# A change to a kernel

A Trainium2 kernel in Tile for eight cores. Each change is traced through the code before it is run; then its result is given, and at the end why.

## The inputs

From the reference program:

~~~python
D_MODEL = 1024
BATCH = 1
SEQ = 512
DEPTH = 2
CHUNK = 64
EPS = 1e-6
A_HEADS = 4
A_WIDTH = D_MODEL
A_HEAD_DIM = A_WIDTH // A_HEADS
CONV_WIDTH = 4
B_HEADS = 8
B_WIDTH = D_MODEL
B_HEAD_DIM = B_WIDTH // B_HEADS
SB_BLOCK = 128
POOL_WINDOWS = (2, 4, 8, 16)
C_GROUPS = len(POOL_WINDOWS)
C_WIDTH = 2 * D_MODEL
C_GROUP_DIM = C_WIDTH // C_GROUPS
N_EVEN = (DEPTH + 1) // 2
N_ODD = DEPTH // 2
EVEN_SPLITS = [A_WIDTH] * 5 + [A_HEADS] * 2 + [B_WIDTH] * 4
EVEN_IN = sum(EVEN_SPLITS)
EVEN_OUT = A_WIDTH + B_WIDTH
ODD_IN = 2 * C_WIDTH
kernel_name = "hybrid_mlstm_stickbreak_pool_trunk"
_drawn_inputs = setup_float32
def setup_float32(seed: int = 0) -> dict:
    key = jax.random.key(0)
    ks = jax.random.split(key, 14)
    f32 = jnp.float32
    x = jax.random.normal(ks[0], (BATCH, SEQ, D_MODEL), f32)
    pre_norm_g = 1.0 + 0.02 * jax.random.normal(ks[1], (DEPTH, D_MODEL), f32)
    post_norm_g = 1.0 + 0.02 * jax.random.normal(ks[2], (DEPTH, D_MODEL), f32)
    w_in_ab = jax.random.normal(ks[3], (N_EVEN, D_MODEL, EVEN_IN), f32) * D_MODEL ** -0.5
    conv_qk = jax.random.normal(ks[4], (N_EVEN, CONV_WIDTH, 2 * A_WIDTH), f32) * CONV_WIDTH ** -0.5
    bias_i = 0.1 * jax.random.normal(ks[5], (N_EVEN, A_HEADS), f32)
    bias_f = 3.0 + 3.0 * jax.random.uniform(ks[6], (N_EVEN, A_HEADS), f32)
    head_norm_g = 1.0 + 0.02 * jax.random.normal(ks[7], (N_EVEN, A_WIDTH), f32)
    w_out_ab = jax.random.normal(ks[8], (N_EVEN, EVEN_OUT, D_MODEL), f32) * EVEN_OUT ** -0.5
    w_in_c = jax.random.normal(ks[9], (N_ODD, D_MODEL, ODD_IN), f32) * D_MODEL ** -0.5
    pool_w = jax.random.normal(ks[10], (N_ODD, C_GROUPS, C_GROUP_DIM, C_GROUP_DIM), f32) * C_GROUP_DIM ** -0.5
    pool_scale = 1.0 + 0.1 * jax.random.normal(ks[11], (N_ODD, C_WIDTH), f32)
    w_out_c = jax.random.normal(ks[12], (N_ODD, C_WIDTH, D_MODEL), f32) * C_WIDTH ** -0.5
    return {"x": x, "pre_norm_g": pre_norm_g, "post_norm_g": post_norm_g,
            "w_in_ab": w_in_ab, "conv_qk": conv_qk, "bias_i": bias_i, "bias_f": bias_f,
            "head_norm_g": head_norm_g, "w_out_ab": w_out_ab,
            "w_in_c": w_in_c, "pool_w": pool_w, "pool_scale": pool_scale, "w_out_c": w_out_c}
def setup_float32(seed=0):
    import zlib
    import numpy as np
    out = dict(_drawn_inputs(seed))
    spreads = {}
    factors = {'post_norm_g': 2.75, 'bias_i': 8.0, 'head_norm_g': 4.288}
    for name, (base, spread) in spreads.items():
        noise = np.random.default_rng([zlib.crc32(name.encode()), seed]).standard_normal(out[name].shape)
        drawn = base * np.exp(spread * noise) if base else spread * noise
        out[name] = __import__('jax').numpy.asarray(drawn.astype(out[name].dtype))
    for name, factor in factors.items():
        out[name] = (out[name] * factor).astype(out[name].dtype)
    return out
def setup_inputs():
    return {k: jnp.asarray(v).astype(jnp.bfloat16) for k, v in setup_float32(0).items()}
~~~

## The kernel

This version passes the check below.

~~~python
import numpy as np
import ml_dtypes
import concourse.bass as bass
from concourse import mybir
F32 = mybir.dt.float32
BF16 = mybir.dt.bfloat16
AF = mybir.ActivationFunctionType
OP = mybir.AluOpType
ET = mybir.EngineType
GROUPS = [list(range(8))]
EPS = 1e-6
def input_shard_spec():
    return {}
def _tables():
    p = np.arange(128)
    ident = (p[:, None] == p[None, :]).astype(np.float32)
    tri = (p[:, None] <= p[None, :]).astype(np.float32)
    negstrict = -(p[:, None] > p[None, :]).astype(np.float32)
    negones = -np.ones((128, 128), np.float32)
    ones = np.ones((128, 128), np.float32)
    pair = ((p[:, None] % 32) == (p[None, :] % 32)).astype(np.float32)
    cb = np.concatenate([ident, negstrict, negones], 1)
    cf = np.concatenate([ident, tri, ones, pair], 1)
    t = np.arange(512)
    q, tt = p // 32, p % 32
    tok = lambda i, r: (r + q) * 64 + i * 32 + tt
    pool = np.zeros((4, 3, 128, 2, 128), np.float32)
    for g, w in enumerate((2, 4, 8, 16)):
        cnt = np.minimum(t + 1, w)
        d = t[None, :] - t[:, None]
        full = ((d >= 0) & (d < w)) / cnt[None, :] - (d == 0)
        for b in range(2):
            for i in range(2):
                pool[g, b, :, i, :] = full[tok(0, 4 * b)][:, tok(i, 4 * b)]
        pool[g, 2, :, 0, :] = full[tok(1, 0)][:, tok(1, 0)]
        pool[g, 2, :, 1, :] = full[tok(1, 0)][:, tok(0, 1)]
    pool = np.ascontiguousarray(np.transpose(pool, (0, 2, 1, 3, 4)).reshape(4, 128, 768))
    bf = ml_dtypes.bfloat16
    return cb.astype(bf), cf, pool.astype(bf)
def kernel(tc, ins, outs):
    nc = tc.nc
    out = outs[0]
    x = ins["x"]
    cb_np, cf_np, pool_np = _tables()
    cb_d = nc.inline_tensor(cb_np, name="cb_tab")
    cf_d = nc.inline_tensor(cf_np, name="cf_tab")
    pool_d = nc.inline_tensor(pool_np, name="pool_tab")
    pid = nc.partition_id()
    p4 = pid % 4
    with (
        tc.sbuf_pool(name="const", bufs=1) as cp,
        tc.sbuf_pool(name="wts", bufs=1) as wp,
        tc.psum_pool(name="ps", bufs=8) as pp,
        tc.manual_schedule(engines={ET.PE, ET.Activation, ET.DVE, ET.Pool, ET.SP}),
    ):
        def psum(dtype=F32, name="ps"):
            n = 512 if dtype == F32 else 1024
            return pp.tile([128, n], dtype, tag="ps", name=name)
        cb = cp.tile([128, 3 * 128], BF16, name="cb")
        cf = cp.tile([128, 4 * 128], F32, name="cf")
        ident = cb[:, 0:128]
        negstrict = cb[:, 128:256]
        negones = cb[:, 256:384]
        identf = cf[:, 0:128]
        trif = cf[:, 128:256]
        onesf = cf[:, 256:384]
        pairf = cf[:, 384:512]
        poolT = cp.tile([128, 3, 2, 128], BF16, name="poolT")
        rows_g = cp.tile([8, 128], BF16, name="rows_g")
        rows_c = cp.tile([16, 128], BF16, name="rows_c")
        rows_p = cp.tile([2, 128], BF16, name="rows_p")
        colg = cp.tile([128, 8], F32, name="colg")
        colc = cp.tile([128, 16], F32, name="colc")
        epst = cp.tile([128, 1], F32, name="epst")
        xown = cp.tile([128, 2, 256], BF16, name="xown")
        gvec = cp.tile([128, 3, 256], BF16, name="gvec")
        gate_b = cp.tile([128, 2], BF16, name="gate_b")
        hng = cp.tile([128, 256], BF16, name="hng")
        gT = cp.tile([128, 8, 2, 64], BF16, name="gT")
        h1T = cp.tile([128, 2, 8, 32], BF16, name="h1T")
        g2T = [cp.tile([128, 8, 64], BF16, name="g2T%d" % i) for i in range(2)]
        x2 = cp.tile([128, 2, 256], BF16, name="x2")
        rec1 = cp.tile([128, 8, 2, 64], BF16, name="rec1")
        rec2 = [cp.tile([128, 8, 256], BF16, name="rec2%d" % i) for i in range(2)]
        rec3 = [cp.tile([128, 8, 64], BF16, name="rec3%d" % i) for i in range(2)]
        rec4 = [cp.tile([128, 8, 256], BF16, name="rec4%d" % i) for i in range(2)]
        w_out0 = wp.tile([128, 16, 1024], BF16, name="w_out0")
        w_out1 = wp.tile([128, 16, 1024], BF16, name="w_out1")
        wpc = wp.tile([128, 8, 512], BF16, name="wpc")
        wzc = wp.tile([128, 8, 256], BF16, name="wzc")
        poolw = wp.tile([128, 4, 256], BF16, name="poolw")
        w_in_r = ins["w_in_ab"][0, :, :].rearrange("(j p) c -> p j c", p=128)
        arm = tc.tile_pool(name="arm", bufs=1)
        sp = arm.__enter__()
        hT = sp.tile([128, 8, 512], BF16, name="hT")
        xt = wp.tile([128, 4, 1024], BF16, name="xt")
        W = sp.tile([128, 8, 5, 256], BF16, name="W")
        Wv = sp.tile([128, 8, 264], BF16, name="Wv")
        def load_x(b):
            nc.sync.dma_start(out=xt[:, b, :], in_=x[0, b * 128:(b + 1) * 128, :])
        def warm(pool, func):
            t = pool.tile([128, 1], F32, tag="warm", bufs=1, name="warm")
            nc.scalar.activation(t[:], epst[:], func)
        idle = cp.tile([128, 512], BF16, name="idle")
        def keep_clock(n):
            ps = psum()
            for _ in range(n):
                nc.tensor.matmul(ps[:], lhsT=idle[:, 0:128], rhs=idle[:], start=True, stop=True)
        nc.vector.memset(idle[:], 0.0)
        keep_clock(5)
        nc.vector.memset(epst[:], EPS)
        mhalf = cp.tile([128, 1], F32, name="mhalf")
        nc.vector.memset(mhalf[:], -0.5)
        nc.scalar.dma_start(out=rows_g[:], in_=ins["pre_norm_g"][0, :].rearrange("(j p) -> j p", p=128))
        nc.sync.dma_start(out=ident, in_=cb_d[:, 0:128])
        load_x(0)
        load_x(1)
        seg0 = p4 * 256 + (pid // 4) * 5128
        nc.sync.dma_start(out=Wv[:, :, 256:264], in_=w_in_r[:, :, 5120:5128])
        nc.sync.dma_start(out=Wv[:, :, 0:256], in_=w_in_r[:, :, bass.ds(seg0 + 2048, 256)])
        load_x(2)
        load_x(3)
        for seg in (1, 0, 3):
            nc.sync.dma_start(out=W[:, :, seg, :], in_=w_in_r[:, :, bass.ds(seg0 + seg * 1024, 256)])
        nc.gpsimd.dma_start(out=cb[:, 128:384], in_=cb_d[:, 128:384])
        warm(cp, AF.Softplus)
        cctx = tc.collective(
            replica_groups=GROUPS, sems=7,
            shared_outs=[rec1[:], rec2[0][:], rec2[1][:], rec3[0][:], rec3[1][:], rec4[0][:], rec4[1][:]])
        cc = cctx.__enter__()
        def inv_sqrt(dst, src, add):
            nc.gpsimd.tensor_scalar(dst, src, add, None, OP.add)
            nc.gpsimd.tensor_tensor(dst, dst, mhalf[:, 0:1], OP.pow)
        def load_w(dst, src, k0, k1):
            nc.sync.dma_start(out=dst[:, k0:k1, :], in_=src[0, k0 * 128:k1 * 128, :].rearrange("(k p) c -> p k c", p=128))
        def fold_t(j):
            tp = psum(BF16)
            for e in range(2):
                for c in range(4):
                    o = (e * 4 + c) * 128
                    nc.tensor.transpose(tp[:, o:o + 128], wpc[:, j + e, c * 128:(c + 1) * 128], ident)
            dstv = wpT[:, :, j * 128:(j + 2) * 128].rearrange("p c (e d) -> p e c d", e=2)
            srcv = tp[:].rearrange("p (e c d) -> p e c d", e=2, c=4)
            if j % 4:
                nc.vector.tensor_copy(dstv, srcv)
            else:
                nc.scalar.copy(dstv, srcv)
        def load_late():
            nc.gpsimd.dma_start(out=poolT[:], in_=pool_d[bass.ds(pid // 2, 1), :, :].rearrange("o p f -> p (o f)"))
            nc.sync.dma_start(out=wpc[:], in_=ins["w_in_c"][0, :, bass.ds((pid // 2) * 512, 512)].rearrange("(j p) c -> p j c", p=128))
            nc.sync.dma_start(out=poolw[:], in_=ins["pool_w"][0, bass.ds(pid // 2, 1), :, bass.ds((pid % 2) * 256, 256)].rearrange("o (j p) c -> p (o j) c", p=128))
            nc.sync.dma_start(out=rows_p[:], in_=ins["pool_scale"][0, bass.ds(pid * 256, 256)].rearrange("(j p) -> j p", p=128))
            for k in range(0, 16, 4):
                load_w(w_out0, ins["w_out_ab"], k, k + 4)
            for q in range(4):
                sl = slice(32 * q, 32 * q + 32)
                cs = slice(256 * q, 256 * q + 256)
                nc.sync.dma_start(out=xown[sl, :, :], in_=x[0, bass.ds(pid * 64, 64), cs].rearrange("(i t) c -> t i c", i=2))
                nc.sync.dma_start(out=gvec[sl, 0:2, :], in_=ins["post_norm_g"][:, cs].partition_broadcast(32))
                nc.sync.dma_start(out=gvec[sl, 2, :], in_=ins["pre_norm_g"][1, cs].partition_broadcast(32))
            nc.sync.dma_start(out=wzc[:], in_=ins["w_in_c"][0, :, bass.ds(pid * 256 + 2048, 256)].rearrange("(j p) c -> p j c", p=128))
        class Start:
            def __init__(self, sp):
                self.sp = sp
                self.tp = [None] * 4
                self.r = sp.tile([128, 4], F32, name="r")
                self.rb = sp.tile([128, 2, 4, 128], BF16, tag="rb", bufs=1, name="rb")
                self.rh = sp.tile([128, 2, 4], BF16, name="rh2")
                self.rbc = sp.tile([128, 512], F32, name="rbc")
            def cols(self):
                rp = psum(BF16)
                nc.tensor.transpose(rp[:, 0:8], rows_g[:], ident[0:8, 0:8])
                nc.vector.tensor_copy(colg[:], rp[:, 0:8])
            def square(self, b):
                junk = self.sp.tile([128, 1024], BF16, tag="junk", bufs=1, name="junk")
                ss = self.sp.tile([128, 1], F32, tag="ss", bufs=4, name="ss")
                nc.scalar.activation(junk[:], xt[:, b, :], AF.Square, scale=1.0 / 32, accum_out=ss[:])
                return ss
            def recip(self, b, q):
                inv_sqrt(self.r[:, b:b + 1], q[:], EPS)
            def trans(self, b):
                tp = psum(BF16)
                for j in range(8):
                    nc.tensor.transpose(tp[:, j * 128:(j + 1) * 128], xt[:, b, j * 128:(j + 1) * 128], ident)
                self.tp[b] = tp
            def evac(self, b):
                nc.vector.tensor_tensor(
                    hT[:, :, b * 128:(b + 1) * 128], self.tp[b][:].rearrange("p (j t) -> p j t", j=8),
                    colg[:].unsqueeze(2).broadcast_to([128, 8, 128]), OP.mult)
            def row_sb(self):
                nc.vector.tensor_copy(self.rh[:, 0, :], self.r[:])
                nc.vector.tensor_tensor(self.rh[:, 1, :], self.r[:], self.rh[:, 0, :], OP.subtract)
                nc.vector.tensor_copy(self.rb[:, 0, :, :], self.rh[:, 0, :].unsqueeze(2).broadcast_to([128, 4, 128]))
                nc.vector.tensor_copy(self.rb[:, 1, :, :], self.rh[:, 1, :].unsqueeze(2).broadcast_to([128, 4, 128]))
            def row(self):
                ps = psum()
                for b in range(4):
                    for e in range(2):
                        nc.tensor.matmul(ps[:, b * 128:(b + 1) * 128], lhsT=self.rb[:, e, b, :], rhs=ident,
                                         start=(e == 0), stop=(e == 1))
                nc.scalar.copy(self.rbc[:], ps[:])
            def run(self, vproj):
                self.cols()
                keep_clock(2)
                q = [None] * 4
                for b in range(2):
                    self.trans(b)
                    q[b] = self.square(b)
                    self.evac(b)
                    self.recip(b, q[b])
                keep_clock(4)
                q[2] = self.square(2)
                q[3] = self.square(3)
                vproj(0)
                self.trans(2)
                self.evac(2)
                self.recip(2, q[2])
                vproj(1)
                self.trans(3)
                self.evac(3)
                self.recip(3, q[3])
                self.row_sb()
                vproj(2)
                vproj(3)
                self.row()
        def proj_fm(seg, cblk):
            ps = psum()
            for j in range(8):
                nc.tensor.matmul(ps[:], lhsT=W[:, j, seg, cblk * 128:(cblk + 1) * 128], rhs=hT[:, j, :], start=(j == 0), stop=(j == 7))
            return ps
        def branch_a(sp):
            nc.sync.dma_start(out=W[:, :, 4, :], in_=w_in_r[:, :, bass.ds(p4 * 256 + 4096, 256)])
            nc.gpsimd.dma_start(
                out=rows_c[:],
                in_=ins["conv_qk"][0, :, :].rearrange("k (w r) -> (k w) r", w=2)[:, bass.ds(p4 * 256, 256)].rearrange("m (j p) -> m j p", p=128))
            nc.gpsimd.dma_start(out=gate_b[:, 0:1], in_=ins["bias_i"][0, bass.ds(p4, 1)].partition_broadcast(128))
            nc.gpsimd.dma_start(out=gate_b[:, 1:2], in_=ins["bias_f"][0, bass.ds(p4, 1)].partition_broadcast(128))
            nc.gpsimd.dma_start(out=hng[:], in_=ins["head_norm_g"][0, bass.ds(p4 * 256, 256)].partition_broadcast(128))
            nc.gpsimd.dma_start(out=cf[:], in_=cf_d[:, :])
            load_late()
            V = sp.tile([128, 4, 256], BF16, tag="Va", name="V")
            ones1 = sp.tile([128, 1], BF16, name="ones1")
            nc.vector.memset(ones1[:], 1.0)
            zero1 = sp.tile([128, 1], F32, name="zero1")
            nc.vector.memset(zero1[:], 0.0)
            gt = sp.tile([128, 4, 8], F32, tag="gt", name="gt")
            st = Start(sp)
            def vproj(b):
                ps = psum()
                for j in range(8):
                    nc.tensor.matmul(ps[:, 0:264], lhsT=hT[:, j, b * 128:(b + 1) * 128], rhs=Wv[:, j, :], start=(j == 0), stop=(j == 7))
                nc.vector.tensor_scalar(gt[:, b, :], ps[:, 256:264], st.r[:, b:b + 1], None, OP.mult)
                nc.scalar.activation(V[:, b, :], ps[:, 0:256], AF.Copy, scale=st.r[:, b:b + 1])
            st.run(vproj)
            rhalf = sp.tile([128, 4], F32, name="rhalf")
            nc.vector.tensor_scalar(rhalf[:], st.r[:], 0.5, None, OP.mult)
            rp = psum(BF16)
            nc.tensor.transpose(rp[:, 0:16], rows_c[:], ident[0:16, 0:16])
            nc.vector.tensor_copy(colc[:], rp[:, 0:16])
            def sm(name, n=4):
                return sp.tile([128, n], F32, tag=name, name=name)
            ig = sm("ig"); fx = sm("fx"); spf = sm("spf"); spx = sm("spx")
            cC = sm("cC"); aa = sm("aa"); Mp = sm("Mp"); fl = sm("fl"); flr = sm("flr")
            bias32 = sm("bias32", 2)
            nc.vector.tensor_copy(bias32[:], gate_b[:])
            nc.vector.tensor_scalar(fx[:], gt[:, :, bass.ds(p4 + 4, 1)].rearrange("p b o -> p (b o)"), bias32[:, 1:2], None, OP.add)
            nc.vector.tensor_scalar(ig[:], gt[:, :, bass.ds(p4, 1)].rearrange("p b o -> p (b o)"), bias32[:, 0:1], None, OP.add)
            nc.scalar.activation(spf[:], fx[:], AF.Softplus, scale=-1.0)
            nc.vector.memset(spx[:, 0:1], 0.0)
            for b in range(1, 4):
                nc.vector.tensor_tensor(spx[:, b:b + 1], spx[:, b - 1:b], spf[:, b - 1:b], OP.add)
            qk = sp.tile([128, 4, 512], BF16, tag="qk", name="qk")
            acc = {}
            def tap(w, c, k):
                i = k * 4 + w * 2 + c
                return colc[:, i:i + 1]
            def conv_mm(w, c, after=None):
                ps = proj_fm(w, c)
                if after:
                    after()
                u = sp.tile([128, 512], F32, tag="u", bufs=2, name="u")
                nc.vector.tensor_tensor(u[:], ps[:], st.rbc[:], OP.mult)
                a = sp.tile([128, 512], F32, tag="acc", bufs=4, name="acc")
                nc.scalar.activation(a[:], u[:], AF.Copy, scale=tap(w, c, 3))
                t0 = None
                if (w, c) != (0, 1):
                    t0 = sp.tile([128, 512], F32, tag="t0", bufs=2, name="t0")
                    nc.gpsimd.tensor_scalar(t0[:], u[:], tap(w, c, 0), None, OP.mult)
                acc[w, c] = (a, u, t0)
            def conv_taps(w, c):
                a, ps, t0 = acc[w, c]
                for k in ((2, 1) if t0 else (2, 1, 0)):
                    sh = 3 - k
                    nc.vector.scalar_tensor_tensor(a[:, sh:], ps[:, 0:512 - sh], tap(w, c, k), a[:, sh:], OP.mult, OP.add)
                if t0:
                    nc.gpsimd.tensor_tensor(a[:, 3:], a[:, 3:], t0[:, 0:509], OP.add)
            def conv_act(w, c):
                nc.scalar.activation(qk[:, w * 2 + c, :], acc[w, c][0][:], AF.Silu)
            conv_mm(1, 0)
            conv_taps(1, 0)
            pc = psum()
            abw = sp.tile([128, 4, 128], F32, tag="rb", bufs=1, name="abw")
            conv_mm(1, 1, lambda: (
                nc.tensor.matmul(pc[:, 0:4], lhsT=trif, rhs=spf[:], start=True, stop=False),
                nc.tensor.matmul(pc[:, 0:4], lhsT=onesf, rhs=spx[:], start=False, stop=True),
                nc.vector.tensor_copy(cC[:], pc[:, 0:4]),
                nc.vector.tensor_tensor(aa[:], cC[:], ig[:], OP.add),
                nc.vector.tensor_copy(abw[:], aa[:].unsqueeze(2).broadcast_to([128, 4, 128]))))
            conv_taps(1, 1)
            conv_mm(0, 0)
            abc_ps = psum()
            for b in range(4):
                nc.tensor.matmul(abc_ps[:, b * 128:(b + 1) * 128], lhsT=abw[:, b, :], rhs=identf, start=True, stop=True)
            Mbc = sp.tile([128, 512], F32, tag="Mbc", name="Mbc")
            nc.vector.tensor_tensor_scan(Mbc[:], abc_ps[:], zero1[:].broadcast_to([128, 512]), 0.0, OP.max, OP.max)
            Wt = []
            for s in range(4):
                n = 512 - 128 * s
                wt = sp.tile([128, n], F32, tag="Wt%d" % s, name="wt")
                nc.scalar.activation(wt[:], Mbc[:, s * 128:], AF.Exp, bias=aa[:, s:s + 1], scale=-1.0)
                Wt.append(wt)
            conv_taps(0, 0)
            conv_mm(0, 1)
            so = sp.tile([128, 4, 256], BF16, tag="so", name="so")
            zg = sp.tile([128, 4, 256], BF16, tag="zg", name="zg")
            def oz_mm(b):
                ps = psum()
                for j in range(8):
                    nc.tensor.matmul(ps[:], lhsT=hT[:, j, b * 128:(b + 1) * 128], rhs=W[:, j, 3:5, :], start=(j == 0), stop=(j == 7))
                return ps
            def oz_act(b, ps):
                nc.scalar.activation(so[:, b, :], ps[:, 0:256], AF.Tanh, scale=rhalf[:, b:b + 1])
                nc.scalar.activation(zg[:, b, :], ps[:, 256:512], AF.Silu, scale=st.r[:, b:b + 1])
                nc.gpsimd.tensor_tensor(zg[:, b, :], zg[:, b, :], hng[:], OP.mult)
            ozp = [oz_mm(0)]
            for b in range(4):
                jk = sp.tile([128, 128], F32, tag="jk", bufs=1, name="jk")
                nc.vector.scalar_tensor_tensor(jk[:], Mbc[:, b * 128:(b + 1) * 128], 1.0, identf, OP.mult, OP.mult, accum_out=Mp[:, b:b + 1])
            nc.vector.tensor_tensor(flr[:], cC[:], Mp[:], OP.subtract)
            nc.scalar.activation(fl[:], flr[:], AF.Exp)
            conv_taps(0, 1)
            for wt in Wt:
                nc.gpsimd.affine_select(out=wt[:, 0:128], in_=wt[:, 0:128], pattern=[[1, 128]], compare_op=OP.is_ge, fill=0.0, base=0, channel_multiplier=-1)
            conv_act(1, 0)
            conv_act(1, 1)
            conv_act(0, 0)
            conv_act(0, 1)
            oz_act(0, ozp[0])
            ozp.append(oz_mm(1))
            oz_act(1, ozp[1])
            ozp.append(oz_mm(2))
            oz_act(2, ozp[2])
            ozp.append(oz_mm(3))
            oz_act(3, ozp[3])
            P = []
            for s in range(4):
                n = 512 - 128 * s
                ps = psum()
                for c in range(2):
                    nc.tensor.matmul(ps[:, 0:n], lhsT=qk[:, 2 + c, s * 128:(s + 1) * 128], rhs=qk[:, c, s * 128:], start=(c == 0), stop=(c == 1))
                pt = sp.tile([128, n], BF16, tag="P%d" % s, name="pt")
                nc.vector.scalar_tensor_tensor(pt[:], ps[:, 0:n], 0.0625, Wt[s][:], OP.mult, OP.mult)
                P.append(pt)
            keep_clock(2)
            nps = []
            def num(b):
                ps = psum()
                for s in range(b + 1):
                    nc.tensor.matmul(ps[:, 0:256], lhsT=P[s][:, (b - s) * 128:(b - s + 1) * 128], rhs=V[:, s, :], start=(s == 0), stop=(s == b))
                nps.append(ps)
            for b in range(3):
                num(b)
            pd = psum()
            for b in range(4):
                for s in range(b + 1):
                    nc.tensor.matmul(pd[:, b:b + 1], lhsT=P[s][:, (b - s) * 128:(b - s + 1) * 128], rhs=ones1[:], start=(s == 0), stop=(s == b))
            num(3)
            keep_clock(2)
            fold_t(0)
            dm = sm("dm"); dn = sm("dn"); e4 = sm("e4"); ss2 = sm("ss2"); rh = sm("rh")
            hz = []
            for b in range(4):
                ha = sp.tile([128, 256], F32, tag="ha", bufs=4, name="ha")
                nc.vector.scalar_tensor_tensor(ha[:], so[:, b, :], 1.0, nps[b][:, 0:256], OP.add, OP.mult)
                hj = sp.tile([128, 256], F32, tag="hj", bufs=1, name="hj")
                nc.scalar.activation(hj[:], ha[:], AF.Square, scale=1.0 / 16, accum_out=ss2[:, b:b + 1])
                z = sp.tile([128, 256], BF16, tag="hz", bufs=4, name="hz")
                (nc.vector if b >= 2 else nc.gpsimd).tensor_tensor(z[:], ha[:], zg[:, b, :], OP.mult)
                hz.append(z)
                if b == 1:
                    nc.vector.scalar_tensor_tensor(dm[:], pd[:, 0:4], -1.0, fl[:], OP.mult, OP.max)
                    nc.vector.tensor_tensor(dn[:], pd[:, 0:4], dm[:], OP.max)
                    nc.vector.scalar_tensor_tensor(e4[:], dn[:], 4.0 * EPS, dn[:], OP.mult, OP.mult)
            for b in range(4):
                inv_sqrt(rh[:, b:b + 1], ss2[:, b:b + 1], e4[:, b:b + 1])
                ya = sp.tile([128, 256], BF16, tag="ya", bufs=4, name="ya")
                nc.vector.tensor_scalar(ya[:], hz[b][:], rh[:, b:b + 1], None, OP.mult)
                tp = psum(BF16)
                for c in range(2):
                    nc.tensor.transpose(tp[:, c * 128:(c + 1) * 128], ya[:, c * 128:(c + 1) * 128], ident)
                src = tp[:, 0:256].rearrange("p (c s t) -> p c s t", c=2, s=2)
                dst = gT[:, 2 * b:2 * b + 2, :, :].rearrange("p s c t -> p c s t")
                if b == 3:
                    nc.vector.tensor_copy(dst, src)
                else:
                    nc.scalar.copy(dst, src)
        def branch_b(sp):
            nc.gpsimd.dma_start(out=cf[:], in_=cf_d[:, :])
            load_late()
            V = sp.tile([128, 4, 256], BF16, tag="Va", name="Vb")
            qk = sp.tile([128, 4, 512], BF16, tag="qk", name="qkb")
            sz = sp.tile([128, 2, 512], BF16, tag="sz", name="sz")
            S32 = [[None] * 4, [None] * 4]
            ZP = [[None] * 4, [None] * 4]
            SBm = [[None] * 4, [None] * 4]
            AA = [[None] * 4, [None] * 4]
            ZN = []
            st = Start(sp)
            def vproj(b):
                ps = psum()
                for j in range(8):
                    nc.tensor.matmul(ps[:, 0:256], lhsT=hT[:, j, b * 128:(b + 1) * 128], rhs=Wv[:, j, 0:256], start=(j == 0), stop=(j == 7))
                nc.scalar.activation(V[:, b, :], ps[:, 0:256], AF.Copy, scale=st.r[:, b:b + 1])
            def q_proj(h):
                ps = proj_fm(0, h)
                nc.vector.scalar_tensor_tensor(qk[:, h, :], ps[:], 128.0 ** -0.5, st.rbc[:], OP.mult, OP.mult)
            def k_proj(h):
                ps = proj_fm(1, h)
                nc.vector.tensor_tensor(qk[:, 2 + h, :], ps[:], st.rbc[:], OP.mult)
            def scores(h):
                for k in range(4):
                    n = 512 - 128 * k
                    ps = psum()
                    nc.tensor.matmul(ps[:, 0:n], lhsT=qk[:, 2 + h, k * 128:(k + 1) * 128], rhs=qk[:, h, k * 128:], start=True, stop=False, skip_group_check=True)
                    ZP[h][k] = ps
            def softplus(h):
                for k in (3, 2, 1, 0):
                    n = 512 - 128 * k
                    s32 = sp.tile([128, n], F32, tag="s32%d" % k, bufs=2, name="s32")
                    nc.scalar.activation(s32[:], ZP[h][k][:, 0:n], AF.Softplus)
                    S32[h][k] = s32
                    sb = sp.tile([128, n], BF16, tag="sb%d" % k, bufs=2, name="sb")
                    nc.gpsimd.affine_select(out=sb[:], in_=s32[:], pattern=[[1, n]], compare_op=OP.is_gt, fill=0.0, base=0, channel_multiplier=-1)
                    SBm[h][k] = sb
            def cums(h):
                for k in (3, 2, 1, 0):
                    n = 512 - 128 * k
                    ps = ZP[h][k]
                    for k2 in range(3, k, -1):
                        off = (k2 - k) * 128
                        nc.tensor.matmul(ps[:, off:n], lhsT=negones, rhs=SBm[h][k2][:], start=False, stop=False, skip_group_check=True)
                    nc.tensor.matmul(ps[:, 0:n], lhsT=negstrict, rhs=SBm[h][k][:], start=False, stop=True, skip_group_check=True)
            def sub(h):
                for k in (3, 2, 1, 0):
                    n = 512 - 128 * k
                    s32 = S32[h][k]
                    nc.vector.tensor_tensor(s32[:], ZP[h][k][:, 0:n], s32[:], OP.subtract)
            def expo(h):
                for k in (3, 2, 1, 0):
                    n = 512 - 128 * k
                    a = sp.tile([128, n], BF16, tag="A%d" % k, bufs=2, name="a")
                    nc.scalar.activation(a[:], S32[h][k][:], AF.Exp)
                    nc.gpsimd.affine_select(out=a[:, 0:128], in_=a[:, 0:128], pattern=[[1, 128]], compare_op=OP.is_gt, fill=0.0, base=0, channel_multiplier=-1)
                    AA[h][k] = a
            def attend(h):
                po = psum()
                for k in range(4):
                    nc.tensor.matmul(po[:, k * 128:512], lhsT=V[:, k, h * 128:(h + 1) * 128], rhs=AA[h][k][:], start=(k == 0), stop=(k == 3), skip_group_check=True)
                nc.vector.scalar_tensor_tensor(
                    gT[:, :, h, :], po[:].rearrange("p (s t) -> p s t", s=8), 0.5, sz[:, h, :].rearrange("p (s t) -> p s t", s=8), OP.mult, OP.mult)
            def zproj(h):
                ps = proj_fm(3, h)
                zn = sp.tile([128, 512], F32, tag="zn", bufs=2, name="zn")
                nc.vector.tensor_tensor(zn[:], ps[:], st.rbc[:], OP.mult)
                ZN.append(zn)
            def zact(h):
                th = sp.tile([128, 512], F32, tag="th", bufs=2, name="th")
                nc.scalar.activation(th[:], ZN[h][:], AF.Tanh, scale=0.5)
                nc.vector.scalar_tensor_tensor(sz[:, h, :], th[:], 1.0, ZN[h][:], OP.add, OP.mult)
            st.run(vproj)
            q_proj(0)
            k_proj(0)
            q_proj(1)
            scores(0)
            softplus(0)
            k_proj(1)
            cums(0)
            sub(0)
            scores(1)
            softplus(1)
            zproj(0)
            expo(0)
            cums(1)
            sub(1)
            zact(0)
            zproj(1)
            expo(1)
            attend(0)
            zact(1)
            attend(1)
            fold_t(0)
        wpT = xt
        with tc.If(pid >= 4) as cmp:
            with tc.tile_pool(name="arm_b", bufs=1) as sp:
                branch_b(sp)
        with cmp.Else():
            with tc.tile_pool(name="arm_a", bufs=1) as sp:
                branch_a(sp)
        arm.__exit__(None, None, None)
        with tc.tile_pool(name="tail", bufs=1) as sp:
            def alltoall(dst, src, i):
                inc = cc.remote_dma_broadcast_einops(
                    dst[:].rearrange("p r c t -> p r (c t)"), src[:].rearrange("p s c t -> p s (c t)"),
                    remote_sem=cc.sems[i], rearrange="R p S f -> S p R f")
                cc.wait_inc(cc.sems[i], inc, acquire=[dst[:]])
            def allgather(dst, src, i):
                inc = cc.remote_dma_broadcast_einops(dst[:], src, remote_sem=cc.sems[i], repeat="R p f -> S p R f")
                cc.wait_inc(cc.sems[i], inc, acquire=[dst[:]])
            def alltoall2(dst, src, i):
                inc = cc.remote_dma_broadcast_einops(dst[:], src[:], remote_sem=cc.sems[i], rearrange="R p S f -> S p R f")
                cc.wait_inc(cc.sems[i], inc, acquire=[dst[:]])
            def square(src, ss):
                jk = sp.tile([128, 256], BF16, tag="rjk", bufs=2, name="rjk")
                nc.scalar.activation(jk[:], src, AF.Square, scale=1.0 / 32, accum_out=ss)
            def pairs(src):
                ps = psum()
                n = src.shape[1]
                nc.tensor.matmul(ps[:, 0:n], lhsT=pairf, rhs=src, start=True, stop=True)
                t = sp.tile([128, n], F32, tag="prs%d" % n, bufs=2, name="prs")
                nc.vector.tensor_copy(t[:], ps[:, 0:n])
                return t[:]
            def out_proj(ps, lhs, w, ks, first, last):
                for k in ks:
                    for q in range(4):
                        nc.tensor.matmul(ps[32 * q:32 * q + 32, 0:256], lhsT=lhs(k), rhs=w[:, k, 256 * q:256 * q + 256],
                                         start=(k == first), stop=(k == last), tile_position=(0, 32 * q), skip_group_check=True)
            wf = sp.tile([128, 8, 256], BF16, name="wf")
            def fold_mm(j, es=(0, 1), ps=None):
                ps = ps or psum()
                for e in es:
                    for c in range(4):
                        nc.tensor.matmul(ps[:, 256 * e:256 * e + 256], lhsT=wpT[:, c, (j + e) * 128:(j + e + 1) * 128], rhs=poolw[:, c, :],
                                         start=(c == 0), stop=(c == 3))
                return ps
            def fold_ev(j, ps, vec):
                src = ps[:].rearrange("p (e c) -> p e c", e=2)
                if vec:
                    nc.vector.tensor_copy(wf[:, j:j + 2, :], src)
                else:
                    nc.scalar.copy(wf[:, j:j + 2, :], src)
            warm(sp, AF.Silu)
            alltoall(rec1, gT, 0)
            gate = sp.tile([1, 6], BF16, name="gate")
            nc.sync.dma_start(out=gate[:, 0:2], in_=rec1[0:1, 0, 0, 0:2])
            for k in range(0, 6, 2):
                load_w(w_out1, ins["w_out_c"], k, k + 2)
            Sx = sp.tile([128, 2], F32, name="Sx")
            for i in range(2):
                jk = sp.tile([128, 256], BF16, tag="rjk", bufs=2, name="rjk")
                nc.scalar.activation(jk[:], xown[:, i, :], AF.Square, scale=1.0 / 32, accum_out=Sx[:, i:i + 1])
            for j in range(2, 8, 2):
                fold_t(j)
            f0 = fold_mm(0)
            rp = psum(BF16)
            nc.tensor.transpose(rp[:, 0:2], rows_p[:], ident[0:2, 0:2])
            psc = sp.tile([128, 2], F32, name="psc")
            nc.vector.tensor_copy(psc[:], rp[:, 0:2])
            x1 = [sp.tile([128, 256], F32, name="x1%d" % i) for i in range(2)]
            lhs1 = [lambda k, i=i: rec1[:, k // 2, k % 2, 32 * i:32 * i + 32] for i in range(2)]
            y1 = [psum() for _ in range(2)]
            S = [sp.tile([128, 3], F32, name="S%d" % i) for i in range(2)]
            yg = [sp.tile([128, 256], F32, name="yg%d" % i) for i in range(2)]
            hy = [sp.tile([128, 256], BF16, name="hy%d" % i) for i in range(2)]
            hx = [sp.tile([128, 256], BF16, name="hx%d" % i) for i in range(2)]
            for i in range(2):
                nc.vector.tensor_tensor(hx[i][:], xown[:, i, :], gvec[:, 2, :], OP.mult)
            negx = sp.tile([128, 2], F32, name="negx")
            biasx = sp.tile([128, 2], F32, name="biasx")
            def xsums():
                ps = pairs(Sx[:])
                nc.vector.tensor_scalar(negx[:], ps, -1.0, None, OP.mult)
                nc.vector.tensor_scalar(biasx[:], ps, EPS, None, OP.add)
            def sums(i):
                square(y1[i][:, 0:256], S[i][:, 0:1])
                nc.vector.tensor_tensor(yg[i][:], y1[i][:, 0:256], gvec[:, 0, :], OP.mult)
                square(yg[i][:], S[i][:, 1:2])
                jv = sp.tile([128, 256], F32, tag="jv", bufs=1, name="jv")
                nc.vector.scalar_tensor_tensor(jv[:], yg[i][:], 2.0 / 1024, xown[:, i, :], OP.mult, OP.mult, accum_out=S[i][:, 2:3])
                nc.vector.tensor_tensor(hy[i][:], yg[i][:], gvec[:, 2, :], OP.mult)
            def norms(i, ps):
                t = sp.tile([128, 4], F32, name="t%d" % i)
                r = t[:, 0:1]
                inv_sqrt(r, ps[:, 0:1], EPS)
                nc.gpsimd.tensor_scalar(t[:, 1:2], ps[:, 1:2], r, ps[:, 2:3], OP.mult, OP.add)
                nc.gpsimd.tensor_scalar(t[:, 2:3], t[:, 1:2], r, negx[:, i:i + 1], OP.mult, OP.max)
                inv_sqrt(t[:, 3:4], t[:, 2:3], biasx[:, i:i + 1])
                dx = sp.tile([128, 128], BF16, tag="dx", bufs=2, name="dx")
                dy = sp.tile([128, 128], BF16, tag="dy", bufs=2, name="dy")
                nc.vector.tensor_scalar(dx[:], ident, t[:, 3:4], None, OP.mult)
                nc.vector.tensor_scalar(dy[:], ident, t[:, 3:4], r, OP.mult, OP.mult)
                return r, dx, dy
            def add1(i, r):
                nc.vector.scalar_tensor_tensor(x1[i][:], yg[i][:], r, xown[:, i, :], OP.mult, OP.add)
            def send1_mm(i, dx, dy):
                tp = psum()
                for f in range(2):
                    nc.tensor.matmul(tp[:, f * 128:(f + 1) * 128], lhsT=hx[i][:, f * 128:(f + 1) * 128], rhs=dx[:], start=True, stop=False)
                    nc.tensor.matmul(tp[:, f * 128:(f + 1) * 128], lhsT=hy[i][:, f * 128:(f + 1) * 128], rhs=dy[:], start=False, stop=True)
                return tp
            def send1(i, tp):
                nc.scalar.copy(
                    h1T[:, i, :, :].rearrange("p (q f) t -> p f q t", f=2),
                    tp[:, 0:256].rearrange("p (f q t) -> p f q t", f=2, q=4))
                allgather(rec2[i], h1T[:, i, :, :].rearrange("p j t -> p (j t)"), 1 + i)
            out_proj(y1[0], lhs1[0], w_out0, range(16), 0, 15)
            fold_ev(0, f0, False)
            sums(0)
            out_proj(y1[1], lhs1[1], w_out0, range(10), 0, 15)
            xsums()
            ps0 = pairs(S[0][:])
            out_proj(y1[1], lhs1[1], w_out0, range(10, 16), 0, 15)
            r0, dx0, dy0 = norms(0, ps0)
            f1 = fold_mm(2, (0,))
            tp0 = send1_mm(0, dx0, dy0)
            sums(1)
            send1(0, tp0)
            nc.sync.dma_start(out=gate[:, 2:4], in_=rec2[0][0:1, 0, 0:2])
            load_w(w_out1, ins["w_out_c"], 6, 7)
            fold_mm(2, (1,), f1)
            f2 = fold_mm(4, (0,))
            ps1 = pairs(S[1][:])
            fold_mm(4, (1,), f2)
            r1, dx1, dy1 = norms(1, ps1)
            fold_ev(2, f1, False)
            f3 = fold_mm(6)
            tp1 = send1_mm(1, dx1, dy1)
            send1(1, tp1)
            nc.sync.dma_start(out=gate[:, 4:6], in_=rec2[1][0:1, 0, 0:2])
            for k in range(7, 16, 3):
                load_w(w_out1, ins["w_out_c"], k, k + 3)
            fold_ev(4, f2, True)
            fold_ev(6, f3, True)
            add1(0, r0)
            add1(1, r1)
            szs = sp.tile([128, 2, 2, 256], F32, name="szs")
            msb = sp.tile([128, 2, 2, 256], BF16, name="msb")
            hall = [rec2[i][:].rearrange("p r (j t) -> p r j t", j=8) for i in range(2)]
            def zproj(i, c, ps, o):
                for j in range(8):
                    nc.tensor.matmul(ps[:, o:o + 256], lhsT=wzc[:, j, c * 128:(c + 1) * 128], rhs=hall[i][:, :, j, :],
                                     start=(j == 0), stop=(j == 7), skip_group_check=True)
            def mproj(i):
                ps = psum()
                for b in range(2):
                    for j in range(8):
                        for q in range(4):
                            nc.tensor.matmul(ps[32 * q:32 * q + 32, 256 * b:256 * b + 256], lhsT=hall[i][:, 4 * b + q, j, :], rhs=wf[:, j, :],
                                             start=(j == 0), stop=(j == 7), tile_position=(0, 32 * q), skip_group_check=True)
                return ps
            def pool(ps, c, i, o):
                for b in range(2):
                    m = msb[:, i, b, c * 128:(c + 1) * 128]
                    if i == 0:
                        nc.tensor.matmul(ps[:, 256 * c + 128 * b:256 * c + 128 * b + 128], lhsT=m, rhs=poolT[:, b, o, :],
                                         start=(b == 0 and c == 0), stop=False, skip_group_check=True)
                    else:
                        n = 96 if o == 0 and b == 1 else 128
                        off = 256 * c + 128 * b + (32 if o == 0 else 0)
                        nc.tensor.matmul(ps[:, off:off + n], lhsT=m, rhs=poolT[:, 2, 1 - o, 0:n],
                                         start=False, stop=True, skip_group_check=True)
            def gated(i):
                for c in range(2):
                    nc.vector.scalar_tensor_tensor(
                        g2T[i][:, :, 32 * c:32 * c + 32], pps[i][:, 256 * c:256 * c + 256].rearrange("p (r t) -> p r t", r=8),
                        psc[:, c:c + 1], szs[:, i, c, :].rearrange("p (r t) -> p r t", r=8), OP.mult, OP.mult)
                alltoall2(rec3[i], g2T[i], 3 + i)
            z0 = psum()
            for c in range(2):
                zproj(0, c, z0, 256 * c)
            nc.scalar.activation(szs[:, 0, :, :], z0[:].rearrange("p (c t) -> p c t", c=2), AF.Silu)
            m0 = mproj(0)
            nc.vector.tensor_copy(msb[:, 0, :, :], m0[:].rearrange("p (b c) -> p b c", b=2))
            m1 = mproj(1)
            for b in range(2):
                nc.scalar.copy(msb[:, 1, b, :], m1[:, 256 * b:256 * b + 256])
            pps = [psum() for _ in range(2)]
            for o in range(2):
                for c in range(2):
                    pool(pps[o], c, 0, o)
            z1 = [psum() for _ in range(2)]
            for o in range(2):
                for c in range(2):
                    pool(pps[o], c, 1, o)
            gated(0)
            zproj(1, 0, z1[0], 0)
            zproj(1, 1, z1[1], 0)
            for c in range(2):
                nc.scalar.activation(szs[:, 1, c, :], z1[c][:, 0:256], AF.Silu)
            gated(1)
            y2 = [psum() for _ in range(2)]
            lhs2 = [lambda k, i=i: rec3[i][:, k // 2, 32 * (k % 2):32 * (k % 2) + 32] for i in range(2)]
            def fin(i):
                ss = sp.tile([128, 1], F32, name="ss%d" % i)
                square(y2[i][:, 0:256], ss[:])
                y = sp.tile([128, 256], F32, tag="yf", bufs=2, name="yf")
                nc.vector.tensor_tensor(y[:], y2[i][:, 0:256], gvec[:, 1, :], OP.mult)
                return y, ss
            def send2(i, y, ss):
                ps = pairs(ss[:])
                r = sp.tile([128, 1], F32, name="rf%d" % i)
                inv_sqrt(r[:], ps, EPS)
                nc.vector.scalar_tensor_tensor(x2[:, i, :], y[:], r[:], x1[i][:], OP.mult, OP.add)
                allgather(rec4[i], x2[:, i, :], 5 + i)
            def store(i):
                for q in range(4):
                    nc.sync.dma_start(
                        out=out[0, :, 256 * q:256 * q + 256].rearrange("(r i t) c -> i t r c", r=8, i=2)[i],
                        in_=rec4[i][32 * q:32 * q + 32, :, :])
            out_proj(y2[0], lhs2[0], w_out1, range(16), 0, 15)
            f = fin(0)
            out_proj(y2[1], lhs2[1], w_out1, range(6), 0, 15)
            send2(0, *f)
            out_proj(y2[1], lhs2[1], w_out1, range(6, 16), 0, 15)
            f = fin(1)
            send2(1, *f)
            store(0)
            store(1)
        cctx.__exit__(None, None, None)
~~~

## The check

Each version is built for the chip and then run in the instruction-level simulator with its race detector on. The run must end, and the outputs must be finite and agree with the reference within bounds. A version can fail by a data race, a semaphore race, a deadlock, NaN or inf, wrong values, a read of memory that it has not written, or a refusal by the build. The simulator fills memory that was never written with NaN and refuses most reads of bytes that still belong to an earlier tile. Tile gives a tile its slot at its first write; tiles of one tag take their slots in the order in which the code first writes them, while other ready work may be reordered; a deadlock over slots is found when the kernel is built.

## Change 1, to the kernel above

~~~diff
--- before.py
+++ after.py
@@ -109,8 +109,6 @@
         nc.vector.memset(idle[:], 0.0)
         keep_clock(5)
         nc.vector.memset(epst[:], EPS)
-        mhalf = cp.tile([128, 1], F32, name="mhalf")
-        nc.vector.memset(mhalf[:], -0.5)
         nc.scalar.dma_start(out=rows_g[:], in_=ins["pre_norm_g"][0, :].rearrange("(j p) -> j p", p=128))
         nc.sync.dma_start(out=ident, in_=cb_d[:, 0:128])
         load_x(0)
@@ -123,22 +121,24 @@
         for seg in (1, 0, 3):
             nc.sync.dma_start(out=W[:, :, seg, :], in_=w_in_r[:, :, bass.ds(seg0 + seg * 1024, 256)])
         nc.gpsimd.dma_start(out=cb[:, 128:384], in_=cb_d[:, 128:384])
-        warm(cp, AF.Softplus)
+        warm(cp, AF.Sqrt)
         cctx = tc.collective(
             replica_groups=GROUPS, sems=7,
             shared_outs=[rec1[:], rec2[0][:], rec2[1][:], rec3[0][:], rec3[1][:], rec4[0][:], rec4[1][:]])
         cc = cctx.__enter__()
         def inv_sqrt(dst, src, add):
-            nc.gpsimd.tensor_scalar(dst, src, add, None, OP.add)
-            nc.gpsimd.tensor_tensor(dst, dst, mhalf[:, 0:1], OP.pow)
+            nc.scalar.activation(dst, src, AF.Sqrt, bias=add)
+            nc.vector.reciprocal(dst, dst)
         def load_w(dst, src, k0, k1):
             nc.sync.dma_start(out=dst[:, k0:k1, :], in_=src[0, k0 * 128:k1 * 128, :].rearrange("(k p) c -> p k c", p=128))
-        def fold_t(j):
+        def fold_t_mm(j):
             tp = psum(BF16)
             for e in range(2):
                 for c in range(4):
                     o = (e * 4 + c) * 128
                     nc.tensor.transpose(tp[:, o:o + 128], wpc[:, j + e, c * 128:(c + 1) * 128], ident)
+            return tp
+        def fold_t_ev(j, tp):
             dstv = wpT[:, :, j * 128:(j + 2) * 128].rearrange("p c (e d) -> p e c d", e=2)
             srcv = tp[:].rearrange("p (e c d) -> p e c d", e=2, c=4)
             if j % 4:
@@ -174,10 +174,12 @@
             def square(self, b):
                 junk = self.sp.tile([128, 1024], BF16, tag="junk", bufs=1, name="junk")
                 ss = self.sp.tile([128, 1], F32, tag="ss", bufs=4, name="ss")
-                nc.scalar.activation(junk[:], xt[:, b, :], AF.Square, scale=1.0 / 32, accum_out=ss[:])
-                return ss
+                nc.scalar.activation(junk[:], xt[:, b, :], AF.Square, accum_out=ss[:])
+                q = self.sp.tile([128, 1], F32, tag="qx", bufs=4, name="q")
+                nc.scalar.activation(q[:], ss[:], AF.Sqrt, bias=epst[:], scale=1.0 / 1024)
+                return q
             def recip(self, b, q):
-                inv_sqrt(self.r[:, b:b + 1], q[:], EPS)
+                nc.vector.reciprocal(self.r[:, b:b + 1], q[:])
             def trans(self, b):
                 tp = psum(BF16)
                 for j in range(8):
@@ -352,6 +354,7 @@
             oz_act(2, ozp[2])
             ozp.append(oz_mm(3))
             oz_act(3, ozp[3])
+            warm(sp, AF.Sqrt)
             P = []
             for s in range(4):
                 n = 512 - 128 * s
@@ -376,7 +379,7 @@
                     nc.tensor.matmul(pd[:, b:b + 1], lhsT=P[s][:, (b - s) * 128:(b - s + 1) * 128], rhs=ones1[:], start=(s == 0), stop=(s == b))
             num(3)
             keep_clock(2)
-            fold_t(0)
+            f0 = fold_t_mm(0)
             dm = sm("dm"); dn = sm("dn"); e4 = sm("e4"); ss2 = sm("ss2"); rh = sm("rh")
             hz = []
             for b in range(4):
@@ -387,12 +390,17 @@
                 z = sp.tile([128, 256], BF16, tag="hz", bufs=4, name="hz")
                 (nc.vector if b >= 2 else nc.gpsimd).tensor_tensor(z[:], ha[:], zg[:, b, :], OP.mult)
                 hz.append(z)
+                if b:
+                    nc.scalar.activation(rh[:, b - 1:b], ss2[:, b - 1:b], AF.Sqrt, bias=e4[:, b - 1:b])
                 if b == 1:
                     nc.vector.scalar_tensor_tensor(dm[:], pd[:, 0:4], -1.0, fl[:], OP.mult, OP.max)
                     nc.vector.tensor_tensor(dn[:], pd[:, 0:4], dm[:], OP.max)
                     nc.vector.scalar_tensor_tensor(e4[:], dn[:], 4.0 * EPS, dn[:], OP.mult, OP.mult)
             for b in range(4):
-                inv_sqrt(rh[:, b:b + 1], ss2[:, b:b + 1], e4[:, b:b + 1])
+                if b == 0:
+                    nc.scalar.activation(rh[:, 3:4], ss2[:, 3:4], AF.Sqrt, bias=e4[:, 3:4])
+                if b % 2 == 0:
+                    nc.vector.reciprocal(rh[:, b:b + 2], rh[:, b:b + 2])
                 ya = sp.tile([128, 256], BF16, tag="ya", bufs=4, name="ya")
                 nc.vector.tensor_scalar(ya[:], hz[b][:], rh[:, b:b + 1], None, OP.mult)
                 tp = psum(BF16)
@@ -404,6 +412,7 @@
                     nc.vector.tensor_copy(dst, src)
                 else:
                     nc.scalar.copy(dst, src)
+            fold_t_ev(0, f0)
         def branch_b(sp):
             nc.gpsimd.dma_start(out=cf[:], in_=cf_d[:, :])
             load_late()
@@ -498,7 +507,7 @@
             attend(0)
             zact(1)
             attend(1)
-            fold_t(0)
+            fold_t_ev(0, fold_t_mm(0))
         wpT = xt
         with tc.If(pid >= 4) as cmp:
             with tc.tile_pool(name="arm_b", bufs=1) as sp:
@@ -526,9 +535,7 @@
                 ps = psum()
                 n = src.shape[1]
                 nc.tensor.matmul(ps[:, 0:n], lhsT=pairf, rhs=src, start=True, stop=True)
-                t = sp.tile([128, n], F32, tag="prs%d" % n, bufs=2, name="prs")
-                nc.vector.tensor_copy(t[:], ps[:, 0:n])
-                return t[:]
+                return ps[:, 0:n]
             def out_proj(ps, lhs, w, ks, first, last):
                 for k in ks:
                     for q in range(4):
@@ -548,7 +555,7 @@
                     nc.vector.tensor_copy(wf[:, j:j + 2, :], src)
                 else:
                     nc.scalar.copy(wf[:, j:j + 2, :], src)
-            warm(sp, AF.Silu)
+            warm(sp, AF.Sqrt)
             alltoall(rec1, gT, 0)
             gate = sp.tile([1, 6], BF16, name="gate")
             nc.sync.dma_start(out=gate[:, 0:2], in_=rec1[0:1, 0, 0, 0:2])
@@ -559,7 +566,7 @@
                 jk = sp.tile([128, 256], BF16, tag="rjk", bufs=2, name="rjk")
                 nc.scalar.activation(jk[:], xown[:, i, :], AF.Square, scale=1.0 / 32, accum_out=Sx[:, i:i + 1])
             for j in range(2, 8, 2):
-                fold_t(j)
+                fold_t_ev(j, fold_t_mm(j))
             f0 = fold_mm(0)
             rp = psum(BF16)
             nc.tensor.transpose(rp[:, 0:2], rows_p[:], ident[0:2, 0:2])
@@ -590,9 +597,9 @@
             def norms(i, ps):
                 t = sp.tile([128, 4], F32, name="t%d" % i)
                 r = t[:, 0:1]
-                inv_sqrt(r, ps[:, 0:1], EPS)
-                nc.gpsimd.tensor_scalar(t[:, 1:2], ps[:, 1:2], r, ps[:, 2:3], OP.mult, OP.add)
-                nc.gpsimd.tensor_scalar(t[:, 2:3], t[:, 1:2], r, negx[:, i:i + 1], OP.mult, OP.max)
+                inv_sqrt(r, ps[:, 0:1], epst[:])
+                nc.vector.tensor_scalar(t[:, 1:2], ps[:, 1:2], r, ps[:, 2:3], OP.mult, OP.add)
+                nc.vector.tensor_scalar(t[:, 2:3], t[:, 1:2], r, negx[:, i:i + 1], OP.mult, OP.max)
                 inv_sqrt(t[:, 3:4], t[:, 2:3], biasx[:, i:i + 1])
                 dx = sp.tile([128, 128], BF16, tag="dx", bufs=2, name="dx")
                 dy = sp.tile([128, 128], BF16, tag="dy", bufs=2, name="dy")
@@ -674,6 +681,7 @@
                         g2T[i][:, :, 32 * c:32 * c + 32], pps[i][:, 256 * c:256 * c + 256].rearrange("p (r t) -> p r t", r=8),
                         psc[:, c:c + 1], szs[:, i, c, :].rearrange("p (r t) -> p r t", r=8), OP.mult, OP.mult)
                 alltoall2(rec3[i], g2T[i], 3 + i)
+            warm(sp, AF.Silu)
             z0 = psum()
             for c in range(2):
                 zproj(0, c, z0, 256 * c)
@@ -697,6 +705,7 @@
             for c in range(2):
                 nc.scalar.activation(szs[:, 1, c, :], z1[c][:, 0:256], AF.Silu)
             gated(1)
+            warm(sp, AF.Sqrt)
             y2 = [psum() for _ in range(2)]
             lhs2 = [lambda k, i=i: rec3[i][:, k // 2, 32 * (k % 2):32 * (k % 2) + 32] for i in range(2)]
             def fin(i):
@@ -708,7 +717,7 @@
             def send2(i, y, ss):
                 ps = pairs(ss[:])
                 r = sp.tile([128, 1], F32, name="rf%d" % i)
-                inv_sqrt(r[:], ps, EPS)
+                inv_sqrt(r[:], ps, epst[:])
                 nc.vector.scalar_tensor_tensor(x2[:, i, :], y[:], r[:], x1[i][:], OP.mult, OP.add)
                 allgather(rec4[i], x2[:, i, :], 5 + i)
             def store(i):
~~~

### Trace

**1. The diff, hunk by hunk.**
- `mhalf` and its memset go.
- `warm(cp, AF.Softplus)` becomes `AF.Sqrt`. `inv_sqrt` moves from two GpSimd ops to a ScalarE `Sqrt` with `bias=add` and a VectorE `reciprocal`. `fold_t` splits into `fold_t_mm` (PSUM tile returned) and `fold_t_ev`.
- `Start.square` sums unscaled squares, then writes a new tile `q` (tag `qx`, 4 bufs). `recip` becomes a reciprocal of `q`.
- `branch_a`: a `warm(sp, AF.Sqrt)` is added; `f0` is held from before the `ha` loop to the end of the arm; the square roots into `rh` move partly into the `ha` loop with `bias=e4[:, b - 1:b]`; the reciprocals go two columns at a time.
- `branch_b` and the tail call the two fold halves.
- `pairs` returns `ps[:, 0:n]` in PSUM, with no SBUF copy.
- `norms` uses VectorE and `epst[:]`; `send2` uses `epst[:]`; three `warm` calls in the tail are changed or added.

**2. Is any use of `mhalf` left, or any float handed to the new `bias`?** `mhalf` was read only inside `inv_sqrt`, whose `pow` line is gone. The callers of `inv_sqrt` left are `norms` (twice) and `send2`, with `epst[:]`, `biasx[:, i:i + 1]` and `epst[:]`. All are [128,1] F32 tiles. `epst` is filled by `nc.vector.memset(epst[:], EPS)` before the first `warm`, so that reader follows its writer.

**3. `square` and `recip`.** Before, the scale was 1/32 inside the square, so the sum was Σx²/1024. Now ss = Σx² and `q` = sqrt(ss/1024 + EPS), the affine being scale·in + bias as the Trainium skill's ScalarE page states. `recip(b, q[b])` gives 1/q into `r[:, b:b + 1]`. The values agree. Four `q` tiles, b = 0, 1, 2, 3, sit in four slots; each is written before its `recip`. In `run`, `q[2]` and `q[3]` are written before `vproj(0)` and read later. The arithmetic is right.

**4. The `ha` loop of `branch_a`, by hand.** `dm`, `dn`, `e4`, `ss2`, `rh` come from `sm(...)`, which only calls `sp.tile`; nothing is written there.

Trip b = 0: `ha` is written, ScalarE writes `ss2[:, 0:1]` through `accum_out`, and `z` is written by GpSimd. `if b:` is false and `if b == 1:` is false. `e4` is still unwritten.

Trip b = 1: `ha`, `ss2[:, 1:2]` and `z` are written. Then comes

`if b:` → `nc.scalar.activation(rh[:, 0:1], ss2[:, 0:1], AF.Sqrt, bias=e4[:, 0:1])`

and only after it

`if b == 1:` → `dm`, `dn`, and `nc.vector.scalar_tensor_tensor(e4[:], dn[:], 4.0 * EPS, dn[:], OP.mult, OP.mult)`.

Question: does anything write `e4[:, 0:1]` before that read? The name `e4` occurs at its creation, in this read, in the one write in the `b == 1` block, and in later reads. There is no other writer. The read comes first in the code.

Could the scheduler turn the pair around? Dependencies are recorded in the order the code gives accesses: an earlier read and a later write make a write-after-read, which makes the `e4` write wait for the activation. So the order is fixed the wrong way. `tc.manual_schedule` names ScalarE and VectorE among its engines, which gives no reason for a swap.

Does the tile even have bytes then? A tile takes its slot at its first write, and the first write of `e4` stands after this read. Either way the [128,1] bias is memory that nothing wrote under that name. The finding: a read of `e4` before its only write.

Trip b = 2 reads `e4[:, 1:2]` after the write. Trip b = 3 reads `e4[:, 2:3]`, and the next loop at b = 0 reads `e4[:, 3:4]`. Those three are in order; only column 0 is bad.

**5. What would column 0 do if nothing refused the read?** `rh[:, 0:1]` would be sqrt(ss2 + NaN), then `reciprocal(rh[:, 0:2])`, `ya` for b = 0, `gT`, and the first alltoall. NaN would follow, but it comes after the read itself.

**6. The reciprocals.** At b = 0, columns 0 and 1 are inverted; at b = 2, columns 2 and 3. Column 3 was written at b = 0 by the activation ahead. Each column is inverted once.

**7. `f0` held in PSUM.** Live banks around it: `num` 0 to 2, `pd`, `num` 3, `f0`, which makes six of eight; then `tp` tiles. The `nps` banks are released once `ha` is written and `pd` after the `e4` block, and the four `tp` tiles follow. `fold_t_ev(0, f0)` precedes every tail tile in the code, so no eighth tile after `f0` is wanted before its evacuation. No cycle shows. `wpT = xt` is bound before the arms are called, and the transposes out of `xt` are finished by data dependency.

**8. `pairs` in PSUM.** `norms` reads `ps[:, 0:1]` on ScalarE, then `ps[:, 1:2]` as tensor with `r` (SBUF) and `ps[:, 2:3]` (PSUM) as pointer scalars on VectorE. The skill's PSUM page allows one PSUM tensor input on VectorE and does not count pointer scalars; both scalars are F32. GpSimd no longer touches `ps`, as it must not. ScalarE and VectorE reads of one bank are ordered through `r`. `negx` and `biasx` both read their `ps` on VectorE. `t[:, 2:3]` + `biasx` stays at or above EPS because of the max with `negx`.

**9. `warm` tiles.** Tag `warm`, one buffer, written and never read; the repeats in the tail are ordered on ScalarE. Growth is a few padded words, partly offset by the removal of `mhalf`.

**10. Weighing.** One fault is certain on every schedule: cores 0 to 3 run `branch_a`, and its ScalarE square root at b = 1 takes `e4[:, 0:1]` as bias before the one instruction that writes `e4`. It is met before any NaN could travel to `rec1`. The forecast is a refusal over a read of memory never written; NaN on the way is the second possibility, should the read be let through.

Verdict before the run: it reads memory that it has not written, or goes out of bounds (chance of passing: 3 in 100).

### Result

The version read memory that it had not written, or went out of bounds.

~~~text
concourse.bass_interp.WorkerFailure: Worker process crashed during simulation: 1 (exit code 1), 2 (exit code 1), 3 (exit code 1), 4 (exit code 1)
Worker 1 raised RuntimeError: Attempt to read data for sbuf tensor e4_949 (id: 151) accessed memory that's uninitialized
(The other workers' errors are in this exception's `raised`, and on stderr.)
~~~

## Trying a fix

Step 4 found it. The message names `e4_949`, the tile `e4`: at `b == 1` the added `Sqrt` takes `bias=e4[:, b - 1:b]` before the only write. Workers 1 to 4 crashed, as many as the cores running `branch_a`; only worker 1's error is printed. The repair puts the `e4` block first.

~~~diff
--- before.py
+++ after.py
@@ -391,10 +391,10 @@
                 (nc.vector if b >= 2 else nc.gpsimd).tensor_tensor(z[:], ha[:], zg[:, b, :], OP.mult)
                 hz.append(z)
-                if b:
-                    nc.scalar.activation(rh[:, b - 1:b], ss2[:, b - 1:b], AF.Sqrt, bias=e4[:, b - 1:b])
                 if b == 1:
                     nc.vector.scalar_tensor_tensor(dm[:], pd[:, 0:4], -1.0, fl[:], OP.mult, OP.max)
                     nc.vector.tensor_tensor(dn[:], pd[:, 0:4], dm[:], OP.max)
                     nc.vector.scalar_tensor_tensor(e4[:], dn[:], 4.0 * EPS, dn[:], OP.mult, OP.mult)
+                if b:
+                    nc.scalar.activation(rh[:, b - 1:b], ss2[:, b - 1:b], AF.Sqrt, bias=e4[:, b - 1:b])
             for b in range(4):
                 if b == 0:
~~~

All four columns of `e4` are now written before the first square root reads column 0, and columns 0 to 3 of `rh` are still each written once before their reciprocals. The `e4` write needs `pd` and `fl`, neither of which depends on `rh`, so the move closes no cycle and adds no tile. The remaining risk is a later fault that the early read hid, such as in the held `f0` or the PSUM results of `pairs`; the counts show none. Chance of passing: 92 in 100.

The patched version passed the check.

The run confirms that writing `e4` above the square root clears the check; it was not run on a chip. The patch cures the fault and keeps every part of the change. The square root of column 0 could instead stand after the `ha` loop, before the first reciprocal; that form was not run. No run tested the other hunks alone.

## Why change 1 failed

The deciding rule is Tile's, applied to the order of two instructions in one trip: it takes dependencies in code order, so a write placed after a read waits for that read and cannot supply it. Before the change, `e4` was read only by `inv_sqrt` in the loop after the `ha` loop, when the block at b = 1 had long been passed.

On a chip (not run) the bias would be whatever bytes lay there; `rh[:, 0:1]` scales `ya` for b = 0 and so reaches `gT`, so the result would be wrong.

The trace in hindsight. The forecast was right. Step 4 decided it: running trips b = 0 and b = 1 by hand and searching for other writers gave the finding. Its count that only column 0 is bad holds: trips b = 2 and b = 3 already read after the write.

One slip, without weight. Step 2 says "All are [128,1] F32 tiles"; `biasx` is a [128, 2] tile, and the operand is its [128, 1] slice. Recounted, the other numbers hold: six live banks with `f0` in step 7, three `warm` edits in the tail.

The patched version keeps the held `f0`, the PSUM result of `pairs` and the `warm` calls, which settles those doubts for the simulator only.

To carry over. When a change moves a read forward into a loop whose producer runs only on one trip, run every trip up to that one line by line: where nothing earlier writes the bytes, a producer that the code reaches only after the new read, in the same trip or a later one, comes too late for it.
